# A change to a kernel

A Trainium2 kernel in Tile. Each change is traced through the code before it is run; then its result is given, and at the end why.

## The inputs

From the reference program:

~~~python
D_MODEL = 1024
BATCH = 1
SEQ = 2048
DEPTH = 1
DEC_BATCH = 8
DEC_SEQ = 4
PAST_LEN = 8192
PAGE_SIZE = 128
HEAD_DIM = 64
N_HEADS = 8
N_KV_HEADS = 2
GROUP = N_HEADS // N_KV_HEADS
ATTN_DIM = N_HEADS * HEAD_DIM
KV_DIM = N_KV_HEADS * HEAD_DIM
WINDOW = 128
BLOCK = WINDOW
ROPE_THETA = 500000.0
ROPE_DIM = HEAD_DIM // 4
CONV_DIM = D_MODEL // 2
CONV_WIDTH = 31
FFN_DIM = -(-8 * D_MODEL // (3 * 256)) * 256
RMS_EPS = 1e-6
LN_EPS = 1e-5
NEG_INF = -1e30
IN_SIZES = (ATTN_DIM, KV_DIM, KV_DIM, CONV_DIM, CONV_DIM, D_MODEL, D_MODEL)
IN_COLS = sum(IN_SIZES)
IN_SPLITS = tuple(int(s) for s in np.cumsum(IN_SIZES)[:-1])
kernel_name = "hybrid_conformer_conv_swa_sink_decoder_step"
_first_inputs = setup_inputs
_narrow_inputs = setup_inputs
~~~

The reference program's inputs, by name, type and shape:

~~~text
x_prompt: float32 [1, 2048, 1024]
x_sample: float32 [8, 4, 1024]
state_k_win: float32 [1, 8, 128, 2, 64]
state_v_win: float32 [1, 8, 128, 2, 64]
state_conv: float32 [1, 8, 30, 512]
c_prompt: float32 [1, 1024]
c_sample: float32 [8, 1024]
norm1_g: float32 [1, 1024]
norm2_g: float32 [1, 1024]
w_ada: float32 [1, 1024, 6144]
b_ada: float32 [1, 6144]
w_in: float32 [1, 1024, 3840]
sinks: float32 [1, 8]
w_attn_o: float32 [1, 512, 1024]
conv_w: float32 [1, 31, 512]
conv_b: float32 [1, 512]
conv_ln_g: float32 [1, 512]
conv_ln_b: float32 [1, 512]
w_conv_o: float32 [1, 512, 1024]
w_out: float32 [1, 1024, 1024]
w_ffn_in: float32 [1, 1024, 5632]
w_ffn_out: float32 [1, 2816, 1024]
final_norm_g: float32 [1024]
~~~

## The kernel

This version passes the check below. Parts that the changes do not touch are left out, as marked.

~~~python
from functools import partial
from contextlib import ExitStack
import numpy as np
import concourse.bass as bass
import concourse.tile as tile
from concourse import mybir
from concourse._compat import with_exitstack
F32 = mybir.dt.float32
F32R = mybir.dt.float32r
AF = mybir.ActivationFunctionType
ALU = mybir.AluOpType
AX = mybir.AxisListType
D = 1024
# ... lines 14 to 23 left out
KD = D // 128
# ... lines 25 to 30 left out
GROUPS = [
    dict(t0=0, w=1024, chunks=[(0, 512), (512, 512)], out=[(0, 336), (336, 336), (672, 352)]),
    dict(t0=1024, w=1056, chunks=[(0, 352), (352, 352), (704, 352)], out=[(0, 352), (352, 352), (704, 352)]),
]
PASSES = [
# ... lines 36 to 105 left out
class Builder:
    def __init__(self, ctx, tc, a, o):
# ... lines 108 to 110 left out
        P = bass.MemoryType.PSUM
        self.big = ctx.enter_context(tc.tile_pool(name="big", bufs=30))
        self.tmpp = ctx.enter_context(tc.tile_pool(name="tmpp", bufs=11))
        self.wrp = ctx.enter_context(tc.tile_pool(name="wrp", bufs=2))
# ... lines 115 to 117 left out
        self.pmm = ctx.enter_context(tc.tile_pool(name="pmm", bufs=4, space=P))
        self.pss = ctx.enter_context(tc.tile_pool(name="pss", bufs=2, space=P))
        self.ptt = ctx.enter_context(tc.tile_pool(name="ptt", bufs=2, space=P))
        self.xT_d = [[self.dram(f"xT{g}_{f}", (128, GROUPS[g]["w"])) for f in range(KD)] for g in range(2)]
        self.x2_d = {(g, c): self.dram(f"x2s{g}{c}", (KD, 128, 352)) for g, c in ((0, 2), (1, 1), (1, 2))}
        self.gate_d = [[self.dram(f"gate{g}_{m}", (128, GROUPS[g]["w"])) for m in range(16)] for g in range(2)]
        self.tasks = []
        self.soon = []
        self.task_t = 0.0
        self.task_dt = 4200
# ... lines 128 to 131 left out
        self.room = self.banks = 0
# ... lines 133 to 135 left out
    def slot(self, name, w=SLOT, dt=F32):
        return self.big.tile([128, w], dt, tag="s", name=name)
    def tmp(self, name, w=512, dt=F32):
        return self.tmpp.tile([128, w], dt, tag="tmp", name=name)
    def mm(self):
        return self.pmm.tile([128, 512], F32, tag="mm", name="mm")
    def ps(self):
        return self.pss.tile([128, 512], F32, tag="ps", name="ps")
    def pt(self):
        return self.ptt.tile([128, 512], F32, tag="pt", name="pt")
    def bank(self):
        self.banks += 1
        return self.mm() if self.banks % 3 else self.pt()
    def add_unit(self, key, fill):
        self.plan.append((key, fill, None))
    def add_parts(self, keys, fills):
        st = {}
        for j, key in enumerate(keys):
            self.plan.append((key, fills[j] if j < len(fills) else None, (st, j)))
    def w_dma(self):
# ... lines 156 to 158 left out
        if fill is not None:
            if i < self.n_boot:
                raw = self.slot("wr0", 1024)
            else:
                src = self.raw_from(i)
                raw = self.slot("wr", 1024) if src == "slot" else self.wrp.tile([128, 1024], F32, tag="wr", name="wr")
                self.raw_live[src] += 1
                self.room -= src == "slot"
# ... lines 167 to 174 left out
    def raw_from(self, i):
        key, _, part = self.plan[i]
        if self.raw_live["wr"] < 2:
            return "wr"
        spare = self.raw_extra and self.room > 0 and not self.raw_live["slot"]
        return "slot" if spare and (part is not None or key[0] == "fo") else None
    def raw_free(self, i):
        src = self.raw_src.pop(i)
        self.raw_live[src] -= 1
        self.room += src == "slot"
# ... lines 185 to 201 left out
    def w_conv(self):
        i = len(self.units)
        raw = self.raws[i]
        key, _, part = self.plan[i]
# ... lines 206 to 267 left out
        live = set(self.pair_of[self.done:])
# ... lines 269 to 279 left out
    def w_done(self, n=1):
        self.done += n
        self.w_prefetch()
    def build_plan(self):
# ... lines 284 to 325 left out
        order = self.in_order(0)
        for q, keys in ((2, []), (0, order[:2]), (3, order[2:3]), (1, order[3:4])):
            for u in range(4):
                self.add_unit(("ada", q, u), ada(q, u))
            for key in keys:
                add_in(key)
        self.n_boot = len(self.plan)
        self.boot_ada = {i for i, (key, *_) in enumerate(self.plan) if key[0] == "ada"}
# ... lines 334 to 338 left out
        for g in range(2):
            for n, key in enumerate(self.in_order(g)):
# ... lines 341 to 373 left out
        for p in range(1, KF // 2 - 1):
            out += [("G1", 2 * p), ("G2", p - 1), ("G1", 2 * p + 1)]
        return out + [("G1", KF - 2), ("G1", KF - 1), ("G2", KF // 2 - 2), ("G2", KF // 2 - 1)]
    def step(self, gens, i=0):
        try:
            return next(gens[i])
        except StopIteration:
            gens.pop(i)
            return 1
    def pump(self, slack=1400, lag=3500):
        if self.tasks and self.T.t >= self.task_t:
            self.task_t = max(self.task_t, self.T.t - 3000) + self.task_dt
            self.step(self.tasks)
        self.V.t = max(self.V.t, self.T.t - lag)
        self.w_prefetch()
        i = 0
        while i < len(self.soon):
            if self.step(self.soon, i) is None:
                i += 1
        i = 0
        while i < len(self.bg) and self.V.t < self.T.t + slack:
            if self.step(self.bg, i) is None:
                i += 1
    def drain(self):
        while self.tasks or self.bg:
            if self.tasks:
                self.step(self.tasks)
            i = 0
            while i < len(self.bg):
                if self.step(self.bg, i) is None:
                    i += 1
        self.V.t = self.T.t
    def run(self, gen):
        for _ in gen:
            pass
    def gemm(self, ps, cw, terms, hi_first=False, mid=False):
        n = len(terms)
        mms = []
        for wh, wl, xh, xl in terms:
            mms += [(0, wh, xh), (1, wh, xl), (0, wl, xh)]
        if hi_first:
            mms.sort(key=lambda t: t[0])
        for i, (_, w, x) in enumerate(mms):
            self.T.matmul(ps[:, :cw], w, x, start=(i == 0), stop=(i == 3 * n - 1))
            if mid and i == 3 * n // 2 - 1:
                self.pump()
    def gemm_tile(self, unit, act, c0, cw, nk=8, mo=0, hi_first=False, mid=False):
        wh = unit[0].rearrange("p (k m) -> p k m", k=nk)
        wl = unit[1].rearrange("p (k m) -> p k m", k=nk)
        ps = self.mm()
        s = slice(mo * 128, mo * 128 + 128)
# ... lines 425 to 431 stand in the diff
        for n, (c0, cw) in enumerate(chunks):
# ... lines 433 to 439 stand in the diff
                    self.w_done()
    def sample_cols(self, g, c0, cw):
        if g == 1 and c0 + cw == GROUPS[1]["w"]:
            return cw - NS, True
        return cw, False
    def bview(self, ap):
        return ap.rearrange("p (b t) -> p b t", t=S_LEN)
    def bvec(self, m, f):
        return m[:, f, 1:9].unsqueeze(2).to_broadcast([128, NB_S, S_LEN])
    def params_load(self):
        nc, a = self.nc, self.a
        crow = self.crow = self.slot("crow", 1024)
        nc.sync.dma_start(out=crow[0:1], in_=a["c_prompt"])
        nc.sync.dma_start(out=crow[1:9], in_=a["c_sample"])
        self.ident = self.const.tile([128, 128], F32, name="ident")
        nc.sync.dma_start(out=self.ident, in_=a["ident"])
    def params(self):
        nc, c, crow = self.nc, self.const, self.crow
        self.crow = None
        self.ones = c.tile([128, 128], F32, name="ones")
        self.V.memset(self.ones, 1.0)
        self.mean_d = c.tile([128, 1], F32, name="mean_d")
        self.V.memset(self.mean_d, 1.0 / D)
        self.mean_c = c.tile([128, 1], F32, name="mean_c")
        self.V.memset(self.mean_c, 1.0 / CD)
        self.mhalf = c.tile([128, 1], F32, name="mhalf")
        self.V.memset(self.mhalf, -0.5)
        self.rv = c.tile([128, 6, 3], F32, name="rv")
        self.V.memset(self.rv, 1.0)
        self.uh = c.tile([128, KC, CW - 1], F32, name="uh")
        self.V.memset(self.uh, 0.0)
        ps = self.pt()
        for k in range(KD):
            self.T.transpose(ps[:, k * 9:k * 9 + 9], crow[:9, k * 128:k * 128 + 128], self.ident[:9, :9])
        cT = self.cT = c.tile([128, KD, 18], F32, name="cT")
        self.V.memset(cT, 0.0)
        nc.scalar.activation(out=cT[:, :, :9], in_=ps[:, :72].rearrange("p (k b) -> p k b", b=9), func=AF.Silu)
        self.cs2 = c.tile([128, KD, 18], F32R, name="cs2")
        self.V.tensor_copy(self.cs2[:, :, :9], cT[:, :, :9])
        self.V.tensor_tensor(out=self.cs2[:, :, 9:], in0=cT[:, :, :9], in1=self.cs2[:, :, :9].bitcast(F32), op=ALU.subtract)
        self.mods = {n: c.tile([128, KD, 9], F32, name=f"mod_{n}") for n in self.MODN}
    def vec_load(self):
        nc, a, c = self.nc, self.a, self.const
        rows = self.vrows = self.slot("vrows", 128)
        r0 = 0
        self.vec = c.tile([128, 76], F32, name="vec")
        self.voff = {}
        for name, n in VROWS:
            nc.sync.dma_start(out=rows[r0:r0 + n], in_=a[name].rearrange("o (n p) -> (o n) p", p=128))
            self.voff[name] = r0
            r0 += n
    def vec_turn(self):
        r0 = sum(n for _, n in VROWS)
        rows, self.vrows = self.vrows, None
        ps = self.pt()
        self.T.transpose(ps[:, :r0], rows[:r0, :], self.ident[:r0, :r0])
        self.V.tensor_copy(self.vec, ps[:, :r0])
    def params2(self):
        nc, a, c = self.nc, self.a, self.const
        self.cw = c.tile([128, KC, CW], F32, name="cw")
        wr = self.slot("cwr", CD)
        nc.sync.dma_start(out=wr[:CW], in_=a["conv_w"][0])
        ps = self.pt()
# ... lines 503 to 531 left out
    def ada_unit(self, q, u):
# ... lines 533 to 535 left out
        if u == 0:
            self.ada_flush()
            self.ada_ps = self.mm()
        ps = self.ada_ps
# ... lines 540 to 547 left out
        self.w_done()
# ... lines 549 to 553 left out
        def tail():
            pt = ps
            for i in range(4):
                self.T.transpose(pt[:, i * 18:i * 18 + 18], row[:18, i * 128:i * 128 + 128], self.ident[:18, :18])
            n, f0 = self.MODN[q // 2], (q % 2) * 4
            dst = self.mods[n][:, f0:f0 + 4]
            p3 = pt[:, :72].rearrange("p (f b) -> p f b", f=4)
# ... lines 561 to 583 left out
    def x_cols(self, g, c0, w):
        if c0 >= 1024:
            return self.a["x_sample"].rearrange("b t d -> (b t) d")[c0 - 1024:c0 - 1024 + w]
        t0 = GROUPS[g]["t0"] + c0
# ... lines 588 to 595 left out
    def x_block(self, g, c0, cw, tiles, ss, keep, squares=True, act=False):
        nc = self.nc
        nf = min(KD, 512 // cw)
        for n, f0 in enumerate(range(0, KD, nf)):
            ps = self.mm() if squares is None and n % 4 > 1 else self.pt()
# ... lines 601 to 618 left out
    def x_squares(self, tiles, ss, vector=False):
# ... lines 620 to 627 left out
    def x_spill(self, g, c0, cw, keep):
        for f in range(KD):
# ... lines 630 to 635 left out
    def x_second(self):
        ss = self.ss1
        blocks = [(i * 256, 256) for i in range(4)] + [(1024, NS)]
        tiles = self.x_load(1, *blocks[0])
        yield None
        for i, (c0, cw) in enumerate(blocks):
# ... lines 642 to 645 left out
    def diag(self, r, t0, toks):
        dg = self.tmp("dg")
        full = sum(1 for _, w in toks if w == 128)
# ... lines 649 to 658 left out
    def diag_bcast(self, dg, toks):
        ps = self.ps()
        full = sum(1 for _, w in toks if w == 128)
# ... lines 662 to 699 left out
    def h_chunk(self, g, keep, rb, c0, cw, fs=range(KD)):
# ... lines 701 to 715 left out
    def h_second(self):
        rbs = []
        self.x_order = [(f, c0, cw) for c0, cw in GROUPS[1]["chunks"] for f in range(KD)]
        self.xs = []
        self.x_fetch(0)
        for c0, cw in GROUPS[1]["chunks"]:
# ... lines 722 to 728 left out
        for i, (c0, cw) in enumerate(GROUPS[1]["chunks"]):
            for _ in range(2):
# ... lines 731 to 738 left out
        for i, (c0, cw) in enumerate(GROUPS[1]["chunks"]):
            yield from self.h_chunk(1, None, rbs[i], c0, cw)
            rbs[i] = None
            self.h_ready = c0 + cw
    def in_evac(self, key):
        nc = self.nc
        kind, g, i = key
        W = GROUPS[g]["w"]
        if kind == "gb":
            sg = self.sg = self.slot("sg")
            def evac(ps, c0, cw):
                nc.scalar.activation(out=sg[:, c0:c0 + cw], in_=ps[:, :cw], func=AF.Sigmoid)
        elif kind == "ga":
            sg = self.sg
            u = self.u[i] = self.slot(f"u{i}", CW - 1 + 1024)
            self.V.tensor_copy(u[:, :CW - 1], self.uh[:, i])
            def evac(ps, c0, cw):
                pw, smp = self.sample_cols(g, c0, cw)
                self.V.tensor_tensor(out=u[:, CW - 1 + c0:CW - 1 + c0 + pw], in0=ps[:, :pw], in1=sg[:, c0:c0 + pw], op=ALU.mult)
                if smp:
                    self.V.tensor_tensor(out=self.us[:, i], in0=ps[:, pw:cw], in1=sg[:, c0 + pw:c0 + cw], op=ALU.mult)
        elif kind in "kvq":
            if kind == "k":
                self.cs = [self.slot("cosT"), self.slot("sinT")]
                t0 = GROUPS[g]["t0"]
                for s in range(2):
                    nc.sync.dma_start(out=self.cs[s][:, :W], in_=self.a["cs"][s][:, t0:t0 + W])
                self.sw = [self.slot(f"sw{s}") for s in range(2)]
                for s in self.sw:
                    nc.gpsimd.memset(s, 0.0)
                if g == 1:
                    nc.scalar.activation(out=self.kg[:, :128], in_=self.kg[:, 1024:1152], func=AF.Copy)
                dst = self.kg[:, 128:128 + W]
            elif kind == "v":
                dst = self.vT = self.slot("vT")
            else:
                dst = self.slot(f"q{i}")
                self.q.append(dst)
            def evac(ps, c0, cw):
                nc.scalar.activation(out=dst[:, c0:c0 + cw], in_=ps[:, :cw], func=AF.Copy)
        else:
            def evac(ps, c0, cw):
                st = self.tmp("gst")
                nc.scalar.activation(out=st[:, :cw], in_=ps[:, :cw], func=AF.Copy)
                nc.scalar.dma_start(out=self.gate_d[g][i][:, c0:c0 + cw], in_=st[:, :cw])
        return evac
    def in_done(self, key):
        nc = self.nc
        kind, g, i = key
        W = GROUPS[g]["w"]
        if kind == "ga":
            self.u_ready[i] = True
            self.V.tensor_copy(self.uh[:, i], self.u[i][:, 1024:1024 + CW - 1])
            if i == 0:
                self.bg.append(self.conv_gen(g))
        elif kind == "k":
            self.rope(self.kg[:, 128:128 + W], self.sw[0], W)
        elif kind == "q":
            then = (lambda: self.tasks.append(self.attn_gen(g))) if i == 3 else None
            self.rope(self.q[i][:, :W], self.sw[(i + 1) % 2], W, then)
            if i == 3:
                self.cs = self.sw = None
    def mixer_in(self, g, skip=0):
        order = self.in_order(g)[skip:]
# ... lines 803 to 810 stand in the diff
        for key in order:
            if key[0] == "k":
                while self.tasks:
                    self.step(self.tasks)
                self.gf = None
                self.task_dt = 4200
            self.gemm_group([key], self.h, g, self.in_evac)
            self.in_done(key)
            if key == ("gate", g, 14):
                self.gate_start(g)
            self.ada_next()
        self.h = None
    def boot_state(self):
        self.q = []
        self.u = [None] * KC
        self.u_ready = [False] * KC
    def rope(self, x, sw, W, then=None):
        nc = self.nc
        cos, sin = self.cs
        for b in (0, 64):
            nc.scalar.dma_start(out=sw[b:b + 8, :W], in_=x[b + 8:b + 16])
            nc.scalar.dma_start(out=sw[b + 8:b + 16, :W], in_=x[b:b + 8])
        nc.gpsimd.tensor_tensor(out=sw[:80, :W], in0=sw[:80, :W], in1=sin[:80, :W], op=ALU.mult)
        def rest():
            yield None
            self.V.tensor_tensor(out=x[:80], in0=x[:80], in1=cos[:80, :W], op=ALU.mult)
            yield None
            self.V.tensor_tensor(out=x[:80], in0=x[:80], in1=sw[:80, :W], op=ALU.add)
            if then is not None:
                yield None
                then()
        self.soon.append(rest())
    def hist_raws(self):
        raws = [self.tmp("hraw") for _ in range(2)]
        for r in range(2):
            self.nc.sync.dma_start(out=raws[r][:120], in_=self.a["state_conv"][0, r * 4:r * 4 + 4].rearrange("b t c -> (b t) c"))
        return raws
    def hist_load(self, raws):
        hist = [self.slot(f"hist{i}", 2 * NB_S * 34).rearrange("p (i b t) -> p i b t", i=2, b=NB_S) for i in range(2)]
        def fill():
            for r in range(2):
                ps = self.pt()
                for i in range(KC):
                    self.T.transpose(ps[:, i * 120:i * 120 + 120], raws[r][:120, i * 128:i * 128 + 128], self.ident[:120, :120])
                for i in range(KC):
                    self.V.tensor_copy(hist[i // 2][:, i % 2, r * 4:r * 4 + 4, :CW - 1],
                                       ps[:, i * 120:i * 120 + 120].rearrange("p (b t) -> p b t", t=CW - 1))
                raws[r] = None
                yield None
            for i in range(KC):
                self.V.tensor_copy(hist[i // 2][:, i % 2, :, CW - 1:], self.bview(self.us[:, i]))
        return hist, fill()
    def conv_state_out(self):
        nc, o = self.nc, self.o
        ps = self.pt()
# ... lines 866 to 870 left out
        ps = self.pt()
# ... lines 872 to 878 left out
    def conv_gen(self, g):
        nc, G = self.nc, GROUPS[g]
        W, chunks = G["w"], G["chunks"]
# ... lines 882 to 894 left out
        waiting = list(range(KC))
# ... lines 896 to 935 left out
        for c0, cw in chunks:
# ... lines 937 to 950 left out
        for c0, cw in chunks:
# ... lines 952 to 965 left out
    def rstd_bcast(self, g, sm, c0, cw, ones, eps):
# ... lines 967 to 969 left out
        ps = self.ps()
# ... lines 971 to 973 left out
        for t, (c, w) in enumerate(toks):
            self.T.matmul(ps[:w, t:t + 1], sm[:, c:c + w], ones, start=True, stop=True)
        full = sum(1 for _, w in toks if w == 128)
# ... lines 977 to 990 left out
    def v_block(self, g, n, i):
        nc = self.nc
        ps = self.pt()
# ... lines 994 to 1002 left out
        src = self.kg[:, (n + 1) * 128:(n + 2) * 128]
        c0 = (bi + 1) % 2 * 128
# ... lines 1005 to 1017 left out
    def attn_scores(self, qs, kv, mask):
# ... lines 1019 to 1022 left out
        P = []
        for j in range(4):
            ps = self.ps() if j < 2 else self.mm()
# ... lines 1026 to 1028 left out
            for n, keys in enumerate((self.kh, self.kl)):
                self.T.matmul(ps[:, :256 + KPAD], qs[:, j], keys[:, kv], start=(n == 0), stop=(n == 1))
# ... lines 1031 to 1047 left out
    def attn_transpose(self, st):
        nc = self.nc
        out = []
        for s in range(2):
            ps = self.pt()
# ... lines 1053 to 1059 left out
    def attn_pv(self, bi, kv, pt, parts):
        nc = self.nc
        o = self.mm()
        for s, (hi, lo) in enumerate(pt):
# ... lines 1064 to 1069 left out
    def attn_gen(self, g):
        nc = self.nc
        if g == 1:
            ps = self.pt()
# ... lines 1074 to 1128 left out
        W = GROUPS[g]["w"]
# ... lines 1130 to 1135 left out
    def sample_attn(self):
# ... lines 1137 to 1144 left out
        for half in range(2):
            ps = self.pt()
# ... lines 1147 to 1154 left out
        for c0, cw in ((0, 512), (512, 512), (1024, NS)):
            masks.append(self.tmp("smask"))
            nc.sync.dma_start(out=masks[-1][:, :cw], in_=a["smask"][:, c0:c0 + cw])
        for name, src in (("k", self.kg[:, 1152:1184]), ("v", self.vT[:, 1024:1056])):
            ps = self.pt()
# ... lines 1160 to 1168 left out
        acc = self.mm()
        for kv in range(2):
# ... lines 1171 to 1173 left out
            for i, (c0, cw) in enumerate(((0, 512), (512, 512), (1024, NS))):
# ... lines 1175 to 1194 left out
            for part in range(3):
# ... lines 1196 to 1206 left out
                ps = self.pt()
# ... lines 1208 to 1225 left out
    def split(self, src, W, name, eng=None):
# ... lines 1227 to 1231 left out
    def gate_start(self, g):
        self.gate_order = [(m, c0, cw) for m in range(16) for c0, cw in GROUPS[g]["out"]]
# ... lines 1234 to 1248 left out
    def mixer_out(self, g):
        nc, G = self.nc, GROUPS[g]
        W, chunks = G["w"], G["out"]
# ... lines 1252 to 1255 left out
        for m in range(8):
# ... lines 1257 to 1260 left out
            for c0, cw in chunks:
                gt = self.gate_next(g)
                ps = self.gemm_tile(wu, av, c0, cw, nk=4, mo=m % 2)
                self.V.tensor_tensor(out=t[:, c0:c0 + cw], in0=ps[:, :cw], in1=gt, op=ALU.mult)
                self.pump()
            if m % 2:
                self.w_done()
                self.ada_next()
        av = self.av = None
        self.drain()
        cv = self.cv
        mv = []
        for m in range(8):
            if m % 2 == 0:
                wu = self.w_next(("co", g, m // 2))
            hi, lo = self.slot("mh", dt=F32R), self.slot("ml", dt=F32R)
            mv.append((hi, lo))
            for c0, cw in chunks:
                t = self.gate_next(g)
                ps = self.gemm_tile(wu, cv, c0, cw, nk=4, mo=m % 2)
                s = slice(c0, c0 + cw)
                self.V.tensor_tensor(out=t, in0=ps[:, :cw], in1=t, op=ALU.mult)
                self.V.tensor_tensor(out=t, in0=t, in1=t2[m][:, s], op=ALU.add)
                nc.scalar.activation(out=hi[:, s], in_=t, func=AF.Copy)
                self.flush_low()
                self.low = partial(self.V.tensor_tensor, out=lo[:, s], in0=t, in1=hi[:, s].bitcast(F32), op=ALU.subtract)
                self.pump()
            t2[m] = None
            if m % 2:
                self.w_done()
                self.ada_next()
        self.flush_low()
        t = cv = self.cv = None
        self.sq = self.slot("sq")
        x2c = [self.pieces(3) for _ in chunks]
        xl = [[t[:, :cw] for t, _ in x2c[ci][:KD]] for ci, (_, cw) in enumerate(chunks)]
        def xload(m, part):
            if m < KD:
                for ci in part:
                    c0, cw = chunks[ci]
                    nc.sync.dma_start(out=xl[ci][m], in_=self.xT_d[g][m][:, c0:c0 + cw])
        def wo_evac(key, part):
            m = key[2]
            xload(m + 2, part)
            def evac(ps, c0, cw):
                s = slice(c0, c0 + cw)
                ci = chunks.index((c0, cw))
                x = xl[ci][m]
                self.residual(ps, x, "G1", m, cw, self.sample_cols(g, c0, cw)[1])
                if m == 0:
                    nc.scalar.activation(out=self.sq[:, s], in_=x, func=AF.Square)
                else:
                    q = self.tmp("sqt")
# ... lines 1314 to 1320 stand in the diff
            self.rl += [t[:, c0:c0 + cw] for hl in mv for t in hl]
            if (g, ci) in ((0, 2), (1, 1)):
                self.fl += x2c[ci]
            else:
                if (g, ci) == (1, 2):
                    self.x2_load((0, 2), x2c[ci])
                else:
                    self.x2_of[g, ci] = xl[ci]
                self.fl.append((x2c[ci][8][0], None))
            if not self.f_open:
                self.f_drop(self.fl)
            x2c[ci] = xl[ci] = None
            self.bg.insert(0, self.rv_gen(g, ci))
        xload(0, (0, 1))
        xload(1, (0, 1))
        for m in range(5):
            self.gemm_group([("wo", g, m)], mv, g, partial(wo_evac, part=(0, 1)), hi_first=(m == 0), chunks=chunks[:2])
            self.ada_next()
        self.ada_flush()
        keys = [("wo", g, m) for m in (5, 6, 7)]
        units = [self.w_next(k) for k in keys]
        evs = [wo_evac(k, (0, 1)) for k in keys]
        self.room, self.fl, self.rl, self.al = 4, [], [], []
        self.build_next(g)
        for ci in (0, 1):
            for u, ev in zip(units, evs):
                ps = self.gemm_tile(u, mv, *chunks[ci])
                if ci == 1:
                    self.w_done()
                ev(ps, *chunks[ci])
                self.pump()
            chunk_done(ci)
            if ci == 0:
                xload(0, (2,))
                xload(1, (2,))
        units = u = evs = ev = None
# ... lines 1357 to 1364 stand in the diff
        mv = xl = x2c = None
    def residual(self, ps, xs, Gn, m, cw, smp):
        pw = cw - NS if smp else cw
        self.V.scalar_tensor_tensor(out=xs[:, :pw], in0=ps[:, :pw], scalar=self.mods[Gn][:, m, 0:1], in1=xs[:, :pw], op0=ALU.mult, op1=ALU.add)
        if smp:
            t = self.small.tile([128, NS], F32, tag="rs", name="rs")
            self.V.tensor_tensor(out=self.bview(t), in0=self.bview(ps[:, pw:cw]), in1=self.bvec(self.mods[Gn], m), op=ALU.mult)
            self.V.tensor_tensor(out=xs[:, pw:cw], in0=xs[:, pw:cw], in1=t, op=ALU.add)
    def pieces(self, n, dt=F32):
        out = []
        for _ in range(n):
            t, used = self.slot("third", dt=dt), [3]
            out += [(t[:, i * 352:i * 352 + 352], used) for i in range(3)]
        return out
    def f_take(self):
        if not self.fl and self.room > 0:
            self.room -= 1
            self.fl = self.pieces(1)
        return self.fl.pop(0) if self.fl else None
    def f_drop(self, vals):
        for _, used in vals:
            if used is not None:
                used[0] -= 1
                self.room += used[0] == 0
        vals.clear()
    def r_take(self, cw):
        if len(self.rl) < 2 and self.room > 0:
            self.room -= 1
            self.r_new += 1
            self.rl += [t for t, _ in self.pieces(1, F32R)]
        return [self.rl.pop(0)[:, :cw] for _ in range(2)] if len(self.rl) > 1 else None
    def act_piece(self, cw):
        if not self.al and self.room + self.raw_live["slot"] > self.reserve:
            self.room -= 1
            self.a_new += 1
            self.al = [t for t, _ in self.pieces(1, F32R)]
        if self.al:
            return self.al.pop(0)[:, :cw], True
        return self.tmp("act", dt=F32R)[:, :cw], False
    def rv_gen(self, g, ci):
        c0, cw = GROUPS[g]["out"][ci]
        toks = self.tok_tiles(g, 0, cw)
# ... lines 1407 to 1413 stand in the diff
        w = toks[-1][1]
        self.V.tensor_scalar(out=vs[:, :n - 1], in0=ps[:, :n - 1], scalar1=RMS_EPS, scalar2=None, op0=ALU.add)
        self.V.tensor_scalar(out=vs[:w, n - 1:n], in0=ps[:w, n - 1:n], scalar1=RMS_EPS, scalar2=None, op0=ALU.add)
        ps = None
        self.nc.gpsimd.tensor_tensor(out=vs[:, :n], in0=vs[:, :n], in1=self.mhalf.to_broadcast([128, n]), op=ALU.pow)
        for _ in range(2):
            yield None
        self.rv_done.add((g, ci))
        if c0 + cw == GROUPS[g]["w"]:
            self.sq = None
            self.room += 1
        yield 0
    def f_rows(self, src):
        cw = GROUPS[src[0]]["out"][src[1]][1]
        while src not in self.rv_done:
# ... lines 1429 to 1435 stand in the diff
        cw = t.shape[1]
        smp = src == (1, 2)
        pw = cw - NS if smp else cw
        A, B = self.mods["A2"], self.mods["B2"]
        self.V.scalar_tensor_tensor(out=t[:, :pw], in0=x[:, :pw], scalar=A[:, f, 0:1], in1=rb[:, :pw], op0=ALU.mult, op1=ALU.mult)
        if smp:
            ts = self.bview(t[:, pw:])
            self.V.tensor_tensor(out=t[:, pw:], in0=x[:, pw:], in1=rb[:, pw:cw], op=ALU.mult)
            self.V.tensor_tensor(out=ts, in0=ts, in1=self.bvec(A, f), op=ALU.mult)
            self.V.tensor_tensor(out=ts, in0=ts, in1=self.bvec(B, f), op=ALU.add)
        self.nc.scalar.activation(out=t[:, :pw], in_=t[:, :pw], func=AF.Identity, bias=B[:, f, 0:1])
    def f_ahead(self):
        nc, V = self.nc, self.V
        sa, sb = PASSES[2]["src"]
        yield from self.f_rows(sa)
        ra = self.f_rb
        yield 0
        yield from self.f_rows(sb)
        rb = self.f_rb
        self.f_rb = None
        s0, s1, s2 = (self.kg[:, i * 352:i * 352 + 352] for i in range(3))
        s3 = self.mask[:, :352]
        hi, lo = (t.rearrange("p a b -> p (a b)")[:, :352] for t in (self.kh, self.kl))
        def load(t, src, f):
            nc.sync.dma_start(out=t, in_=self.x2_d[src][f])
        def out(name, k, v):
            nc.scalar.activation(out=hi, in_=v, func=AF.Copy)
            nc.gpsimd.tensor_tensor(out=lo, in0=v, in1=hi.bitcast(F32), op=ALU.subtract)
            yield 0
            for t, d in zip((hi, lo), self.op_d[name][k]):
                nc.sync.dma_start(out=d, in_=t.bitcast(F32))
            yield 0
        def minus(o, x, y):
            V.tensor_tensor(out=o, in0=x, in1=y, op=ALU.subtract)
        for k in range(4):
            load(s0, sa, k)
            load(s1, sb, k)
            load(s2, sb, k + 4)
            load(s3, sa, k + 4)
            yield 0
            self.f_value(s0, s0, sa, k, ra)
            yield from out("p1", k, s0)
            self.f_value(s1, s1, sb, k, rb)
            minus(s0, s1, s0)
            yield from out("p5", k, s0)
            self.f_value(s2, s2, sb, k + 4, rb)
            minus(s1, s2, s1)
            yield from out("p7", k, s1)
            yield from out("p3", k, s2)
            minus(s0, s2, s0)
            yield from out("p6", k, s0)
            self.f_value(s3, s3, sa, k + 4, ra)
            yield from out("p2", k, s3)
            minus(s3, s3, s0)
            yield from out("p4", k, s3)
    def f_reload(self):
        for name in PRODUCTS:
            self.h2[name] = []
            for k in range(4):
                while True:
                    hl = self.r_take(352)
                    if hl:
                        break
                    yield None
                for t, d in zip(hl, self.op_d[name][k]):
                    self.nc.sync.dma_start(out=t.bitcast(F32), in_=d)
                self.h2[name].append(tuple(hl))
                hl = t = None
                if k % 2:
                    yield 0
            self.h2_n += 1
        self.raw_extra = True
        self.rl = []
    def x2_fetch(self, n=1):
        while self.x2_order and len(self.xs) < 3 + n:
            src, f = self.x2_order.pop(0)
            t = self.tmp("xx")
            self.nc.scalar.dma_start(out=t[:, :352], in_=self.x2_d[src][f])
            self.xs.append(t[:, :352])
        return self.xs.pop(0) if n else None
    def f_split(self, name, vals, eng):
        for v, _ in vals:
            yield from self.f_half(name, v, eng)
        self.h2_n += 1
    def f_half(self, name, v, eng):
        while True:
            hl = self.r_take(v.shape[1])
            if hl:
                break
            yield None
        hi, lo = hl
        self.nc.scalar.activation(out=hi, in_=v, func=AF.Copy)
        eng.tensor_tensor(out=lo, in0=v, in1=hi.bitcast(F32), op=ALU.subtract)
        self.h2.setdefault(name, []).append((hi, lo))
        hl = hi = lo = None
# ... lines 1531 to 1537 stand in the diff
        self.x2_fetch(0)
        self.bg.append(self.f_reload() if p == 2 else self.f_build(p))
    def f_build(self, p):
        V, Q = self.V, self.nc.gpsimd
        cw = PASSES[p]["cw"]
        def piece():
            while True:
                t = self.f_take()
                if t:
                    return t[0][:, :cw], t[1]
                yield None
        def minus(out, x, y):
            V.tensor_tensor(out=out, in0=x, in1=y, op=ALU.subtract)
        sa, sb = PASSES[p]["src"]
        yield from self.f_rows(sa)
        rb = self.f_rb
        a, b2 = [], []
        for f in range(KD):
            a.append((yield from piece()))
            self.f_value(a[f][0], self.x2_fetch() if p == 1 else self.x2_of[sa][f], sa, f, rb)
            yield 0
        self.f_rb = rb = None
        yield from self.f_split("p1", a[:4], V)
        yield from self.f_split("p2", a[4:], Q)
        yield from self.f_rows(sb)
        rb = self.f_rb
        for k in range(4):
            b1, t2 = self.tmp("b1")[:, :cw], self.tmp("t2")[:, :cw]
            b2.append((yield from piece()))
            self.f_value(b1, self.x2_of[sb][k], sb, k, rb)
            self.f_value(b2[k][0], self.x2_of[sb][k + 4], sb, k + 4, rb)
            yield 0
            minus(a[k][0], b1, a[k][0])
            minus(b1, b2[k][0], b1)
            minus(t2, b2[k][0], a[k][0])
            minus(a[k + 4][0], a[k + 4][0], t2)
            yield 0
            yield from self.f_half("p6", t2, V)
            yield from self.f_half("p7", b1, Q)
            b1 = t2 = None
        self.f_rb = rb = None
        self.h2_n += 2
        self.f_drop(self.fl)
        self.f_open = False
        t1, a = a[:4], a[4:]
        yield from self.f_split("p5", t1, V)
        self.f_drop(t1)
        yield from self.f_split("p3", b2, Q)
        self.f_drop(b2)
        yield from self.f_split("p4", a, V)
        self.f_drop(a)
        self.raw_extra = True
        self.rl = []
    def f_product(self, ps, name, p, f):
# ... lines 1592 to 1601 left out
        cw = PASSES[p]["cw"]
# ... lines 1603 to 1609 left out
        self.w_done()
        if f == KF - 1:
            ops = self.h2.pop(name)
            if name == PRODUCTS[-1]:
                ops = xh = xl = None
                self.room += 16 * (p < 2) + self.r_new
    def f_gate(self, p, f):
        nc, V, cw = self.nc, self.V, PASSES[p]["cw"]
# ... lines 1618 to 1623 left out
        tmp = lambda name: self.tmp(name)[:, :cw]
# ... lines 1625 to 1637 left out
        ps = product("p5")
        add(ub, ps, u3)
        add(u2, ps, u2)
        ps = None
# ... lines 1642 to 1645 left out
        add(u3, product("p4"), u3)
        out = []
        for g, u in ((ga, u3), (u2, ub)):
            V.tensor_tensor(out=u, in0=u, in1=g, op=ALU.mult)
            hi, lo = self.act_piece(cw), self.act_piece(cw)
            nc.scalar.activation(out=hi[0], in_=u, func=AF.Copy)
            nc.gpsimd.tensor_tensor(out=lo[0], in0=u, in1=hi[0].bitcast(F32), op=ALU.subtract)
            out.append((hi, lo))
        self.act[f] = out
        self.pump()
    def f_down(self, p, pair, last):
        P = PASSES[p]
        cw = P["cw"]
        fs = (2 * pair, 2 * pair + 1)
        def part(w, e, j):
            g, ci = P["src"][e]
            for i in range(4):
                m = j * 4 + i
                ps = self.bank()
                s = [slice(c + i * 128, c + i * 128 + 128) for c in (0, 512)]
                self.gemm(ps, cw, [(w[0][:, c], w[1][:, c], *(t for t, _ in self.act[f][e])) for f, c in zip(fs, s)])
                self.residual(ps, self.x2_of[g, ci][m], "G2", m, cw, (g, ci) == (1, 2))
                self.pump(*((500, 1500) if last and p == 2 else ()))
        if last and p == 2:
            w = [self.w_next(("fo", p, pair, j)) for j in range(2)]
            for e in (1, 0):
                for j in range(2):
                    part(w[j], e, j)
                self.tasks.append(self.final(p, e, self.x2_of.pop(P["src"][e])))
            self.w_done(2)
        else:
            for j in range(2):
                w = self.w_next(("fo", p, pair, j))
                for e in range(2):
                    part(w, e, j)
                self.w_done()
            if last:
                for e in range(2):
                    (self.finals if p == 0 else self.tasks).append(self.final(p, e, self.x2_of.pop(P["src"][e])))
        for f in fs:
            for hl in self.act.pop(f):
                self.al += [t for t, kept in hl if kept]
    def ffn(self, p):
        nc = self.nc
        self.act = {}
        order = self.ffn_order()
        for step, key in enumerate(order):
            last = step == len(order) - 1
            if key[0] == "G1":
                if p == 1 and key[1] == 1:
                    self.task_dt = 5500
                    self.tasks.append(self.f_ahead())
# ... lines 1698 to 1707 stand in the diff
                if p == 0:
                    self.h, self.h_ready, self.h2_free = [None] * KD, 0, True
                    self.bg.append(self.h_second())
                elif p == 1:
                    while self.tasks:
                        self.step(self.tasks)
                    self.room -= 1
# ... lines 1715 to 1721 stand in the diff
            self.f_down(p, key[1], last)
        self.al = []
        if p == 0:
# ... lines 1725 to 1730 stand in the diff
        for m, t in enumerate(self.x2_of[src]):
            self.nc.sync.dma_start(out=t, in_=self.x2_d[src][m])
    def final(self, p, e, x2):
        nc = self.nc
# ... lines 1735 to 1759 stand in the diff
            self.fin = None
    def final_out(self, p, t, w, ps, ss, ys, last):
        nc = self.nc
        ysam = self.o["y_sample"].rearrange("b t d -> (b t) d")
        for i in range(2):
            y, s = ys[i], slice(i * 512, i * 512 + 512)
            if p < 2 or i == 0 and not last:
                nc.scalar.activation(out=y[:w], in_=ps[i][:w], func=AF.Copy, scale=ss[:w, 0:1])
                nc.gpsimd.tensor_tensor(out=y[:w], in0=y[:w], in1=self.gf[:w, s], op=ALU.mult)
            else:
                self.V.scalar_tensor_tensor(out=y[:w], in0=ps[i][:w], scalar=ss[:w, 0:1], in1=self.gf[:w, s], op0=ALU.mult, op1=ALU.mult)
            k = min(w, T - t)
            if k > 0:
                nc.sync.dma_start(out=self.o["y_prompt"][0, t:t + k, s], in_=y[:k])
            if k < w:
                k = max(k, 0)
                nc.sync.dma_start(out=ysam[t + k - T:t + w - T, s], in_=y[k:w])
    def boot(self):
        nc = self.nc
        (c0, cw), (c1, _) = GROUPS[0]["chunks"]
        order = self.in_order(0)[:4]
        self.booting = True
        self.params_load()
        self.raw_to(4)
        x0 = self.x_load(0, c0, cw)
        self.vec_load()
        self.raw_to(11)
        self.params()
        self.conv_to(4)
        for u in range(4):
            self.ada_unit(2, u)
        def halves():
            pair = [self.slot(f"xT{f}", 1024) for f in range(KD // 2)]
            return [p[:, e:e + 512] for p in pair for e in (0, 512)]
        keep = halves()
        ss0 = self.const.tile([128, 2, 9], F32, name="ss0")
        self.ss1 = self.const.tile([128, 2, 9], F32, name="ss1")
        self.V.memset(self.ss1, 1.0)
        self.x_squares(x0, ss0, True)
        self.run(self.x_block(0, c0, cw, x0, ss0, keep, None))
        x0 = None
        self.vec_turn()
        self.ada_flush()
        self.x_rstd(ss0, 0, 4)
        toks = self.tok_tiles(0, c0, cw)
        dg = self.diag(ss0[:, 0], 0, toks)
        self.conv_to(8)
        self.ada_unit(0, 0)
        self.ada_unit(0, 1)
        self.ada_unit(0, 2)
        rb = self.diag_bcast(dg, toks)
# ... lines 1811 to 1814 left out
        self.h = [None] * KD
        self.boot_state()
        wu = [self.w_next(order[i]) for i in range(2)]
        pss = [self.mm() for _ in range(2)]
# ... lines 1819 to 1833 left out
        wu.append(self.w_next(order[2]))
# ... lines 1835 to 1837 left out
        pss.append(self.mm())
# ... lines 1839 to 1842 left out
        wu.append(self.w_next(order[3]))
# ... lines 1844 to 1856 left out
        evs = [self.in_evac(k) for k in order]
# ... lines 1858 to 1867 left out
        pss.append(self.mm())
# ... lines 1869 to 1882 left out
        pss = [self.mm() for _ in range(2)]
        for k in range(8):
            part(k, c1, (0, 1))
        for i, key in enumerate(order):
            ps = pss[i] if i < 2 else self.gemm_tile(wu[i], self.h, c1, cw)
            evs[i](ps, c1, cw)
            self.w_done()
# ... lines 1890 to 1892 left out
    def program(self):
# ... lines 1894 to 1897 left out
        self.x2_of, self.rv_done = {}, set()
        self.boot()
        for g in range(2):
# ... lines 1901 to 1904 left out
            if g == 0:
                while self.h_ready == 0:
# ... lines 1907 to 1923 left out
def kernel(**inputs):
# ... lines 1925 to 1942 left out
    return tuple(r.results[0][f"out_{name}"] for name, _ in _OUTS)
~~~

## The check

Each version is built for the chip and then run in the instruction-level simulator with its race detector on. The run must end, and the outputs must be finite and agree with the reference within bounds. A version can fail by a data race, a semaphore race, a deadlock, NaN or inf, wrong values, a read of memory that it has not written, or a refusal by the build. The simulator fills memory that was never written with NaN and refuses most reads of bytes that still belong to an earlier tile. Tile gives a tile its slot at its first write; tiles of one tag take their slots in the order in which the code first writes them, while other ready work may be reordered; a deadlock over slots is found when the kernel is built.

## Change 1, to the kernel above

~~~diff
--- before.py
+++ after.py
@@ -425,7 +425,7 @@
         self.gemm(ps, cw, [(wh[:, k, s], wl[:, k, s], act[k][0][:, c0:c0 + cw], act[k][1][:, c0:c0 + cw]) for k in range(nk)],
                   hi_first, mid)
         return ps
-    def gemm_group(self, keys, act, g, evac, hi_first=False, ready=None, chunks=None):
+    def gemm_group(self, keys, act, g, evac, hi_first=False, ready=None, chunks=None, mid=False):
         units = [self.w_next(k) for k in keys]
         evs = [evac(k) for k in keys]
         chunks = chunks or GROUPS[g]["chunks"]
@@ -433,7 +433,7 @@
             while ready is not None and ready() < c0 + cw:
                 self.step(self.bg)
             for u, ev in zip(units, evs):
-                ps = self.gemm_tile(u, act, c0, cw, hi_first=hi_first)
+                ps = self.gemm_tile(u, act, c0, cw, hi_first=hi_first, mid=mid)
                 ev(ps, c0, cw)
                 self.pump()
                 if n == len(chunks) - 1:
@@ -803,8 +803,8 @@
         if g == 1:
             self.boot_state()
             self.tasks += self.finals
-            self.task_dt = 4000
-            self.gemm_group(order[:3], self.h, g, self.in_evac, True, lambda: self.h_ready)
+            self.task_dt = 1900
+            self.gemm_group(order[:3], self.h, g, self.in_evac, True, lambda: self.h_ready, mid=True)
             for key in order[:3]:
                 self.in_done(key)
             order = order[3:]
@@ -1314,7 +1314,7 @@
                     nc.scalar.activation(out=q[:, :cw], in_=x, func=AF.Square)
                     self.V.tensor_tensor(out=self.sq[:, s], in0=self.sq[:, s], in1=q[:, :cw], op=ALU.add)
                 if (g, ci) in self.x2_d:
-                    nc.sync.dma_start(out=self.x2_d[g, ci][m][:, :cw], in_=x)
+                    nc.scalar.dma_start(out=self.x2_d[g, ci][m][:, :cw], in_=x)
             return evac
         def chunk_done(ci):
             c0, cw = chunks[ci]
@@ -1357,8 +1357,8 @@
         for m in range(8):
             u, ev = self.w_next(("wo", g, m)), wo_evac(("wo", g, m), (2,))
             ps = self.gemm_tile(u, mv, *chunks[2], mid=True)
+            self.w_done()
             ev(ps, *chunks[2])
-            self.w_done()
             self.pump()
         u = ev = ps = None
         chunk_done(2)
@@ -1407,7 +1407,7 @@
         n = len(toks)
         ps = self.ps()
         vs = self.rv[:, g * 3 + ci]
-        for _ in range(6 if ci == 2 else 2):
+        for _ in range(6 if ci == 2 else 4):
             yield None
         for t, (c, w) in enumerate(toks):
             self.T.matmul(ps[:w, t:t + 1], self.sq[:, c0 + c:c0 + c + w], self.mean_d, start=True, stop=True)
@@ -1429,7 +1429,7 @@
             yield None
         toks = self.tok_tiles(0, 0, cw)
         dg = self.diag(self.rv[:, src[0] * 3 + src[1]], 0, toks)
-        for _ in range(2):
+        for _ in range(3):
             yield None
         self.f_rb = self.diag_bcast(dg, toks)
     def f_value(self, t, x, src, f, rb):
@@ -1531,7 +1531,7 @@
         yield 0
     def build_next(self, p):
         self.h2, self.h2_n, self.r_new, self.a_new, self.f_open = {}, 0, 0, 0, True
-        self.reserve = 7 if p == 2 else 1
+        self.reserve = 1
         self.raw_extra = False
         self.x2_order = [((0, 2), f) for f in range(KD)] if p == 1 else []
         self.xs = []
@@ -1698,10 +1698,6 @@
                 if p == 2 and key[1] == 2:
                     while self.tasks:
                         self.step(self.tasks)
-                    self.room -= 6
-                    self.reserve = 1
-                    for src in PASSES[2]["src"]:
-                        self.x2_load(src, self.pieces(3))
                 self.f_gate(p, key[1])
                 continue
             if key[1] == KF // 2 - 2:
@@ -1715,7 +1711,7 @@
                     a_new = self.a_new
                     self.build_next(2)
             if last:
-                self.task_dt = 3200
+                self.task_dt = 1700 if p == 1 else 3200
                 if p < 2:
                     self.gf = self.slot("gf", 1024)
                     nc.sync.dma_start(out=self.gf, in_=self.a["final_norm_g"].partition_broadcast(128))
@@ -1725,6 +1721,13 @@
             self.raw_extra = False
         elif p == 1:
             self.room += a_new
+    def x2_again(self, src):
+        pieces = self.pieces(3)
+        cw = GROUPS[src[0]]["out"][src[1]][1]
+        self.x2_of[src] = [t[:, :cw] for t, _ in pieces[:KD]]
+        for m, t in enumerate(self.x2_of[src]):
+            self.nc.sync.dma_start(out=t, in_=self.x2_d[src][m])
+            yield None
     def x2_load(self, src, pieces):
         cw = GROUPS[src[0]]["out"][src[1]][1]
         self.x2_of[src] = [t[:, :cw] for t, _ in pieces[:KD]]
@@ -1735,25 +1738,28 @@
         cw = PASSES[p]["cw"]
         for c, w in self.tok_tiles(0, 0, cw):
             end = p == 2 and e == 0 and c + w == cw
-            ps = (self.mm(), self.mm()) if end else (self.ps(), self.pt())
+            ps = (self.mm(), self.mm()) if end else (self.ps(), self.ps() if p == 1 else self.pt())
             ss = self.small.tile([128, 2], F32, tag="fs", name="fs")
             ys = [self.tmp("y"), self.tmp("y")]
             for i in range(2):
                 for f in range(4):
                     self.T.transpose(ps[i][:w, f * 128:f * 128 + 128], x2[i * 4 + f][:, c:c + w], self.ident)
                 nc.scalar.activation(out=ys[i][:w], in_=ps[i][:w], func=AF.Square, accum_out=ss[:w, i:i + 1])
+            if p < 2:
+                yield 0
             self.V.tensor_tensor(out=ss[:w, 0:1], in0=ss[:w, 0:1], in1=ss[:w, 1:2], op=ALU.add)
             self.V.tensor_scalar(out=ss[:w, 0:1], in0=ss[:w, 0:1], scalar1=1.0 / D, scalar2=RMS_EPS, op0=ALU.mult, op1=ALU.add)
             nc.gpsimd.tensor_tensor(out=ss[:w, 0:1], in0=ss[:w, 0:1], in1=self.mhalf[:w], op=ALU.pow)
             self.flush_final()
             self.fin = partial(self.final_out, p, PASSES[p]["t0"] + e * cw + c, w, ps, ss, ys, end)
             ps = ss = ys = None
+            yield 0
             if p < 2:
                 self.flush_final()
-            yield 0
+                yield 0
         if p == 1:
             x2 = None
-            self.room += 3
+            self.soon.append(self.x2_again(PASSES[2]["src"][e]))
     def flush_final(self):
         if self.fin is not None:
             self.fin()
~~~

### Trace

1. Hunks in order:
   - `gemm_group` gains `mid`, passed to `gemm_tile` (`mm` banks, extra `pump`).
   - `mixer_in(1)`: `task_dt` 4000 to 1900, `mid=True` for the first three keys.
   - The `x2_d` spill moves from the sync to the scalar queue.
   - `mixer_out` third chunk: `w_done` goes before `ev`.
   - `rv_gen`: 4 empty yields for `ci` 0 and 1, was 2.
   - `f_rows`: 3 yields between `diag` and `diag_bcast`, was 2.
   - `build_next`: `reserve` is 1 for pass 2, was 7.
   - `ffn(2)` at G1 2: `room -= 6`, `reserve = 1` and two `x2_load` calls go; the task drain stays.
   - `task_dt` is 1700 after pass 1.
   - New `x2_again`: three "third" slots of tag `s`, eight DMAs, one per step.
   - `final`: pass 1 takes two `ps` banks; passes 0 and 1 get two more yields per token tile; `room += 3` becomes an `x2_again` in `soon`.

2. Mid-gemm pump. `gemm` calls `self.pump()` at `i == 3*n//2 - 1`, which is i=11 of 24. Could it break the accumulation? The group writes its own `mm` bank, start only at i=0, stop at i=23. Work in the pump takes other tiles, and two live tiles do not share a bank, so no other start clears its bits (the Trainium skill's PSUM page: clearing is per bank and quadrant). The operand list is complete before i=0, and `ready() < c0 + cw` was waited out before the tile. Closed.

3. Spill queue. `nc.scalar.dma_start(out=self.x2_d[g, ci][m]..., in_=x)` follows `self.residual(...)` on x. SBUF and DRAM are both legal for a DMA from ACT, with no cast or transpose. Queue position does not order a DMA that reads what an earlier DMA wrote, as the Trainium skill's DMA page warns; for the spill and its later reads, tracked dependencies must do it. The reads already come from both queues: `x2_fetch` on scalar, `x2_load` and `f_ahead` on sync. Thus neither queue was relied on for order. The body of `dram` is left out.

4. `w_done` before `ev`. The 24 matmuls of `u` are already emitted, so a prefetch or conversion into the pair is a WAR that the tile dependencies cover. `ev` reads `ps` and x, and no weight. `gemm_group` and the chunk 0/1 loop already mark a unit done before or after its evacuation, and `ev` takes no weight. Closed.

5. `rv_gen` delay. Can `self.sq` become None before chunk 0 or 1 reads it? It is cleared by the `ci == 2` generator, created after eight more tiles. Each has a mid pump and an end pump, so 16 pumps, then 6 more yields. A `ci=1` generator needs 4 yields before its matmuls. It stands at the front of `bg`, and `V.t` is held near `T.t`, so a starved generator is improbable though not excluded by count alone. The `ps` tile is created before the yields but gets its slot at its first matmul, after them. Closed with that small reserve.

6. `f_rows`. `dg` (one of 11 `tmp` slots) lives one pump longer. Its only reader is the matmul of `diag_bcast`, which needs one `ps` bank and no later `tmp` tile in the printed calls. Nothing else writes `self.rv` column group src after `rv_done`. Closed.

7. `final`, pass 1. `(self.ps(), self.ps())` fills both `pss` slots. Held over two yields, then `flush_final` emits the last readers before the next token tile asks for two more. Who else takes `ps` meanwhile? These tasks run in G1 0 and G1 1 of pass 2 and in the drain at G1 2; `f_reload` takes no bank, and `f_ahead` finished in the `while self.tasks` drain before `build_next(2)`. `f_down` uses `bank()`, that is `mm` or `pt`. No competing user. Width is 512 fp32, one bank; transposes write [w,128] at f*128, so 512 columns are filled before the Square.

8. `final`, pass 0. One `ps` and one `pt` now stay open while `h_second` and other generators may ask for banks. Could that form a cycle? The pending `final_out` reads `ps`, `ss`, `ys`, `gf`; it allocates nothing. Another user's second bank would wait for it, likely without a cycle. Step count: cw=336 gives 3 token tiles, two halves, 3 yields each, 18 steps. The first group has 9 gemm tiles with two pumps each, 18 pumps. Any rest is drained before `("k",1)` and before `self.gf = None`. Slot total before k: h 16, x2 6, gf 1, sg 1, u 2, or 26 of 30; what `conv_gen` adds is left out. A late release there is the possible deadlock, but the shorter `task_dt` and doubled pumps keep the finals early.

9. Slot budget. At `build_next` in `mixer_out`: mv 16, `x2c` 9, `sq` 1, `room` 4, total 30. In a pass: x2 takes 6, leaving 24. Seven products of 4 pairs are 56 pieces, 19 slots. In pass 2 gf takes 1, so 30-6-1-19 = 4 remain for act pieces and a raw. Before, finals added 3+3 and G1 2 took 6, while `reserve=7` protected those six. Now the six never enter `room`, so `reserve=1` is the matching value.

10. Does `f_reload` need the missing six? At the pass change the 24 hold gf 1 and perhaps 4 act slots: 19 remain after pass 1's operands go, and `self.room += a_new` adds the act slots before pass 2's first gate. A live raw slot returns through `raw_free`. The need of 19 is met without the six. Closed.

11. Does `x2_again` find its slots? `x2 = None` precedes the append, and `x2_of.pop` had removed the other reference. The pending `final_out` has been flushed and never held x2. Three slots go, three come: 30 is not exceeded. The first writes fall at m=0, 3, 6.

12. Is each x2 piece written before `residual` reads it? This is the sharp question, since one DMA is emitted per pump. At G1 2 the drain ends both finals, so both generators are at least in `soon`. Worst case only the printed last `self.pump()` of `f_gate` comes before G2 0: one DMA each, and `x2_of[src]` is set. In `f_down`, e=0, m=i is preceded by 1+i pumps, hence i+1 DMAs: m=0 has 1, m=3 has 4. For e=1 four more pumps passed: m=0 has 5, m=3 has 8. For j=1 all eight are out. `soon` is stepped whatever `V.t` is. If G2 0 follows G1 2, as the loop at p=1 prints (`("G1", 2), ("G2", 0), ("G1", 3)`), the margin is exact or better. The head of that list is left out, but p=1 gives the first `G2, 0`.

13. Contents: `PASSES[2]["src"][e]` keys `x2_d`; `f_ahead` read the same tensors, and both halves e=0,1 are reloaded. Pass 1's final pops only its own keys, so the new entries are not removed. `gf` of pass 1 stays for pass 2.

14. Weighing. No certain fault. The riskiest new access is `residual` on `x2_of[...][m]` in the first `f_down` of pass 2; it is closed by the drain at G1 2, the `pump` ending `f_gate`, and one `pump` per tile in `part`. The leftover risk is a slot or bank cycle from finals held longer beside unseen generators, which the build would report as a deadlock. The forecast is a pass.

Verdict before the run: it passes the check (chance of passing: 80 in 100).

### Result

The version passed the check. It also gave the right result on a Trainium2 chip.

## Why change 1 passed

A near version deadlocked:

~~~text
DeadlockException: Deadlock detected!
Tile ub_23644 (needed by I-23658, InstTensorTensor from kernel.py::82) is waiting for a slot of tag 'tmp' of pool 'tmpp' (bufs=11); all of that tag's slots are held by act_23299, act_23300, act_23304, act_23305, act_23502, act_23503, act_23507, act_23508, ga_23580, u2_23560, u3_23620.
Tile wr_23687 (needed by I-23688, InstDMACopy from kernel.py::287) is waiting for a slot of tag 'wr' (without tag= or offset=, a tile's tag is its name) of pool 'wrp' (bufs=2); all of that tag's slots are held by wr_23498, wr_23598.
[cut]
~~~

From that version to this one:

~~~diff
--- before.py
+++ after.py
@@ -1532,5 +1532,5 @@
     def build_next(self, p):
         self.h2, self.h2_n, self.r_new, self.a_new, self.f_open = {}, 0, 0, 0, True
-        self.reserve = 7 if p == 2 else 1
+        self.reserve = 1
         self.raw_extra = False
         self.x2_order = [((0, 2), f) for f in range(KD)] if p == 1 else []
@@ -1699,5 +1699,4 @@
                     while self.tasks:
                         self.step(self.tasks)
-                    self.reserve = 1
                 self.f_gate(p, key[1])
                 continue
~~~

The easiest break is the `tmp` pool. In `act_piece`, if `self.room + self.raw_live["slot"] > self.reserve` is false and `self.al` is empty, the piece comes from `self.tmp("act")`, one of 11 slots.

The old `reserve` of 7 fitted a `room` that each pass 1 `final` raised with `self.room += 3`. It kept back the six slots that `self.room -= 6` took at G1 2. Now `x2_again` takes those slots directly and `room` never gains six. By the slot count about 4 remain for act pieces, which cannot exceed 7. `self.reserve = 1` in `build_next` lets the act pieces use them.

The near version kept 7 until G1 2. Its message shows eight `act` tiles in `tmp`, four for each of two gates, plus `ga`, `u2` and `u3`: 11 held, and `ub` waits. Likely this is the third gate of pass 2. The acts of a pair are released after that pair's `f_down`, and G2 0 follows G1 2, so resetting the reserve at G1 2 came too late. The `wr` wait is likely a consequence.

In the earlier passing kernel `room` could exceed 7 once both finals had added 3, by the same slot count 4 + 6 = 10. The rule comes from the code and the message.

The new reloads also hold: `x2_again` issues one DMA per `pump`, and `f_down` reads m=0 after at least one.

The trace in hindsight. The forecast was right. Step 9 decided it: 30-6-1-19 = 4, and "`reserve=1` is the matching value". Step 10 backed it for the 19 operand slots, and step 12's DMA count holds (1 to 4 for e=0, 5 to 8 for e=1). Step 9 did not follow the other branch, where a reserve too high sends eight act pieces to `tmp`; step 14 named the `residual` reads as riskiest instead. The pass settles for this build the slot doubt of step 8, which rested on the left-out body of `conv_gen`, and the starvation doubt of step 5. Step 12 assumed the left-out head of `ffn_order`.

To carry over. When a change stops returning slots to a hand-kept counter such as `room`, recheck each threshold compared with it, and count the fallback pool with the threshold both met and unmet.
